# A change to a kernel

A Trainium2 kernel in raw Bass. Each change is traced through the code before it is run; then its result is given, and at the end why.

## The inputs

From the reference program:

~~~python
D_MODEL = 1024
BATCH = 1
SEQ = 512
DEPTH = 2
HEAD_DIM = 64
N_Q_HEADS = 8
N_KV_HEADS = 2
GQA_GROUP = N_Q_HEADS // N_KV_HEADS
WINDOW = 128
ROPE_THETA = 10000.0
RET_HEADS = 4
RET_QK_DIM = 128
RET_V_DIM = 2 * RET_QK_DIM
RET_CHUNK = 128
RET_THETA = 10000.0
D_FF = 4 * D_MODEL
EPS = 1e-6
ATT_Q = N_Q_HEADS * HEAD_DIM
ATT_KV = N_KV_HEADS * HEAD_DIM
RET_QK = RET_HEADS * RET_QK_DIM
RET_V = RET_HEADS * RET_V_DIM
SPLIT_SIZES = (ATT_Q, ATT_KV, ATT_KV, RET_QK, RET_QK, RET_V, RET_V, D_MODEL, D_MODEL)
W_IN = sum(SPLIT_SIZES)
SPLIT_POINTS = tuple(int(v) for v in np.cumsum(SPLIT_SIZES)[:-1])
GRID_W = 64
CTX_LEN = 256
D_MIX = D_MODEL
D_MLSTM = D_MIX // 2
D_NA = D_MIX - D_MLSTM
H_MLSTM = D_MLSTM // HEAD_DIM
H_NA = D_NA // HEAD_DIM
N_GATE = 4 * H_MLSTM
D_IN = 4 * D_MLSTM + 3 * D_NA + N_GATE
MLSTM_CHUNK = 64
NA_ROWS_MAX = 8
NA_COLS = 16
D_FF_2 = 4 * D_MODEL
N_MOD = 6
ROPE_BASE = 10000.0
F_BIAS_LO = 3.0
F_BIAS_HI = 6.0
_drawn_inputs = setup_inputs
def setup_inputs(seed=0):
    out = dict(first_inputs(seed))
    for name, value in second_inputs(seed + 1).items():
        if name != "x":
            out[name + "_2"] = value
    return out
def setup_inputs(seed=0):
    import zlib
    import numpy as np
    out = dict(_drawn_inputs(seed))
    spreads = {}
    factors = {'sinks': 6.938,
     'norm1_g_2': 5.777,
     'mlstm_norm_g_2': 8.0,
     'rpb_2': 8.0,
     'norm2_g_2': 4.381,
     'final_g_2': 2.844}
    for name, (base, spread) in spreads.items():
        noise = np.random.default_rng([zlib.crc32(name.encode()), seed]).standard_normal(out[name].shape)
        drawn = base * np.exp(spread * noise) if base else spread * noise
        out[name] = jnp.asarray(drawn.astype(out[name].dtype))
    for name, factor in factors.items():
        out[name] = (out[name] * factor).astype(out[name].dtype)
    return out
~~~

## The kernel

This version passes the check below. Parts that the changes do not touch are left out, as marked.

~~~python
P = 128
D_MODEL, SEQ, DEPTH = 1024, 512, 2
KT = D_MODEL // P
TT = SEQ // P
D_FF = 4 * D_MODEL
QUARTERS = D_FF // D_MODEL
EPS = 1e-6
HEAD = 64
WINDOW = 128
ATT_HEADS, ATT_GROUPS = 8, 2
ATT_Q, ATT_KV = 512, 128
RET_HEADS, RET_QK, RET_V = 4, 128, 256
CTX = 256
ALL = CTX + SEQ
ST = ALL // P
CT = CTX // P
GRID_W, GRID_ROWS, NA_COLS, NA_ROWS = 64, 8, 16, 8
H2 = 8
NMOD = 6
RING, RAW = 4, 2
# ... lines 21 to 49 left out
    at = np.cumsum([0, ATT_Q, ATT_KV, ATT_KV, RET_HEADS * RET_QK, RET_HEADS * RET_QK,
                    RET_HEADS * RET_V, RET_HEADS * RET_V, D_MODEL])
# ... lines 52 to 64 left out
        rows = np.concatenate(pair)
# ... lines 66 to 120 left out
def hybrid_then_dit(nc, dram, out):
# ... lines 122 to 124 left out
    F, R = mybir.dt.float32, mybir.dt.float32r
    ALU, ACT, AX = mybir.AluOpType, mybir.ActivationFunctionType, mybir.AxisListType
    ds = bass.ds
    KB = 1024
    BASE = 16512
    def sb(name, at, shape, dt=F):
        return nc.alloc_sbuf_tensor_at(name, [P, *shape], dt, offset=BASE + int(at))
    x = sb("x", 0, [KT, SEQ])
    w_raw = sb("w_raw", 24 * KB, [RAW, KT * P])
    w_hi = sb("w_hi", 32 * KB, [RING, KT * P], R)
    w_lo = sb("w_lo", 48 * KB, [RING, KT * P], R)
    h_hi = sb("h_hi", 64 * KB, [KT, SEQ], R)
    h_lo = sb("h_lo", 88 * KB, [KT, SEQ], R)
    CONST = 112 * KB
    c0 = sb("c0", CONST, [3 * P])
    ident, ones, swap_half = c0[:, 0:P], c0[:, P:2 * P], c0[:, 2 * P:3 * P]
# ... lines 141 to 158 left out
    DYN = 135 * KB
# ... lines 160 to 191 left out
    c_hi = sb("c_hi", 64 * KB, [KT, ALL], R)
    c_lo = sb("c_lo", 88 * KB, [KT, ALL], R)
    C2 = 2 * SEQ + 2 * P + GRID_W
    c2 = sb("c2", CONST + 1536, [C2])
    rope_cos, rope_sin = c2[:, 0:SEQ], c2[:, SEQ:2 * SEQ]
    causal = [c2[:, 2 * SEQ:2 * SEQ + P], c2[:, 2 * SEQ + P:2 * SEQ + 2 * P]]
    col_mask = c2[:, 2 * SEQ + 2 * P:C2]
    GATE = CONST + 1536 + 4 * C2
# ... lines 200 to 208 left out
    sq_2 = sb("sq_2", DYN + 48 * KB, [2, ALL])
    hf_2 = sb("hf_2", DYN + 54 * KB, [2, ALL])
    diag_2 = sb("diag_2", DYN + 60 * KB, [ST, P])
    qn = sb("qn", DYN, [4, ALL])
    kn = sb("kn", DYN + 12 * KB, [4, ALL])
# ... lines 214 to 241 stand in the diff
    cx_spill = nc.dram_tensor("cx_spill", [P, KT, CTX], F, kind="Internal").ap()
    m_spill = nc.dram_tensor("m_spill", [2, H2, ALL], F, kind="Internal").ap()
    RET_COL = [0, 512, 896, 1152, 1280]
    ctx = ExitStack()
    with ctx:
        ps = ctx.enter_context(nc.psum_tensor("ps", [P, 8, SEQ], F))
# ... lines 248 to 254 left out
        hi_ready, lo_ready, chunk_used = sem("hi_ready"), sem("lo_ready"), sem("chunk_used")
        bank_read = [sem(f"bank_read{j}") for j in range(RING)]
# ... lines 257 to 277 left out
        units = [(n, g, i) for n in range(TT) for g in range(ATT_GROUPS) for i in range(2)]
        cx_loaded, c2_loaded, xf_done, spilled, reloaded = sem("cx_loaded"), sem("c2_loaded"), sem("xf_done"), sem("spilled"), sem("reloaded")
        mod_ready, gain_ready = sem("mod_ready"), sem("gain_ready")
        z_ready, zrot_ready, ztok_ready, rope_part, rope_2 = sem("z_ready"), sem("zrot_ready"), sem("ztok_ready"), sem("rope_part"), sem("rope_2")
# ... lines 282 to 284 left out
        ns_ready, nsx_done, nsc_done, nmx_done, nneg_ready = sem("ns_ready"), sem("nsx_done"), sem("nsc_done"), sem("nmx_done"), sem("nneg_ready")
        nexp_done, nrec_done, np_ready, npt_ready = sem("nexp_done"), sem("nrec_done"), sem("np_ready"), sem("npt_ready")
        npt_copied, npv_ready, nhi_ready, nlo_ready = sem("npt_copied"), sem("npv_ready"), sem("nhi_ready"), sem("nlo_ready")
# ... lines 288 to 293 left out
        G_VN, G_GATE, G_QM, G_VM, G_OM, G_OUT2, G_UP = 2, 3, 4, 6, 7, 8, 10
        START_2 = DEPTH * G1
        X, C = slice(CTX, ALL), slice(0, CTX)
# ... lines 297 to 303 stand in the diff
            return list(range(t, CT)) if t < CT else list(range(CT)) + list(range(t, ST))
        def gw_layout(first):
            at, runs, where = 0, [[] for _ in range(ST)], {}
# ... lines 307 to 344 left out
        def _(pe):
# ... lines 346 to 405 left out
                def scores(u):
                    n, g, i = units[u]
                    rows = slice(g * HEAD, (g + 1) * HEAD)
                    keys = slice(max(n - 1, 0) * P, (n + 1) * P)
                    wide = keys.stop - keys.start
                    for e in range(2):
                        last = nc.tensor.matmul(ps[:, u % 2, e * 2 * P:e * 2 * P + wide], aq[rows, 2 * i + e, n * P:(n + 1) * P],
                                                ak[rows, keys], start=True, stop=True)
                    last.then_inc(sc_ready, 1)
                def weighted(u):
                    n, g, i = units[u]
                    pe.wait_ge(pt_copied, l * N_ATT + (u + 1))
                    if u >= 2:
                        pe.wait_ge(olo_ready, l * N_ATT + (u - 1))
                    first = 0 if n else 1
                    for b in range(first, 2):
                        last = nc.tensor.matmul(ps[g * HEAD:(g + 1) * HEAD, 4 + u % 2, 0:2 * P],
                                                av[:, n - 1 + b, g * HEAD:(g + 1) * HEAD], pt_sb[:, u % 2, b, :, :],
                                                start=(b == first), stop=(b == 1))
                    last.then_inc(pv_ready, 1)
# ... lines 426 to 542 left out
            def chunk_2(g, j, hi, lo, need_ctx=True, pads=0):
                arrive(g, j, pads)
                for k in range(KT):
                    last = blocks_2(j, k, hi(k), lo(k), need_ctx)
# ... lines 547 to 605 stand in the diff
                for t in range(ST):
                    bank = ps[:, 0, t * P:(t + 1) * P] if t < TT else ps[:, 1, (t - TT) * P:(t - TT + 1) * P]
                    last = nc.tensor.transpose(bank, key_w[:, t * P:(t + 1) * P], ident)
                last.then_inc(key_ready, 1)
                pe.wait_ge(key_copied, L + 1)
                def scores(h):
                    rows = slice(h % 2 * HEAD, h % 2 * HEAD + HEAD)
# ... lines 613 to 622 stand in the diff
                    b = 4 + 2 * (h % 2)
                    pe.wait_ge(mg_ready, L * N_UNITS + (h + 1) * ST)
                    if h >= 2:
# ... lines 626 to 640 left out
                for f in range(4):
                    for t in range(first, ST):
                        bank = ps[:, 2 * f + 1, t * P:(t + 1) * P] if t < CT else ps[:, 2 * f, (t - CT) * P:(t - CT + 1) * P]
# ... lines 644 to 646 left out
            for L in range(DEPTH):
                need_ctx = L + 1 < DEPTH
                first = 0 if need_ctx else CT
                g0 = START_2 + L * G2
                nz = L * 16
# ... lines 652 to 654 left out
                with pe.Fori(0, G_VN) as i:
                    for j in range(RING):
                        normed(g0 + i, j)
# ... lines 658 to 680 stand in the diff
                    pe.wait_ge(bank_read[j], g0 + G_OM + 3)
                mlstm(L, first)
                pe.wait_ge(ylo_ready, L * 4 + 4)
                y_hi = lambda k: ym_hi[:, k, :] if k < 4 else yn_hi[:, k - 4, :]
# ... lines 685 to 703 left out
        def _(act):
            def split(g, j):
                act.wait_ge(chunk_used, g * RING + (j + 1))
                act.wait_ge(raw_ready[j % RAW], g * 32 + 16 * (RING // RAW + 1 + j // RAW))
                nc.scalar.activation(w_hi[:, j, :], w_raw[:, j % RAW, :], ACT.Copy).then_inc(hi_ready, 1)
# ... lines 709 to 839 left out
            def norm_2(n, first, m, L, col, read=None):
                for k in range(KT):
# ... lines 842 to 849 left out
                    nc.scalar.activation(sq_2[:, k % 2, X], x[:, k, :], ACT.Square).then_inc(sq_ready, 1)
                act.wait_ge(sq_used, n * KT + KT)
                nc.scalar.activation(rms[:, 0, first:ST], ps[:, 4, first:ST], ACT.Sqrt, bias=eps[:, 0:1], scale=1.0 / D_MODEL).then_inc(std_ready, 1)
                if m is None:
                    return
                for k in range(KT):
                    act.wait_ge(hf_ready, m * KT + (k + 1))
                    at = L * ADA + col + k
                    if first == 0:
                        nc.scalar.activation(c_hi[:, k, C], hf_2[:, k % 2, C], ACT.Identity, bias=mod[:, 1, at:at + 1])
                    nc.scalar.activation(c_hi[:, k, X], hf_2[:, k % 2, X], ACT.Identity, bias=mod[:, 0, at:at + 1]).then_inc(hhi_ready, 1)
# ... lines 861 to 912 stand in the diff
                nc.scalar.activation(cum_f[f, :], cum_f[f, :], ACT.Exp).then_inc(gate_a, 1)
                act.wait_ge(gate_a, L * 3 + 1)
                nc.scalar.activation(cum_f[f, :], cum_f[f, :], ACT.Ln, bias=ones[f, 0:1]).then_inc(gate_a, 1)
            def gate_rows_end(L):
                act.wait_ge(gate_v, L * 9 + 9)
                for d in range(2):
                    act.dma_start(m_spill[d, :, :], run_m[32 * d:32 * d + H2, :]).then_inc(m_stored, 16)
                nc.scalar.activation(key_w[64:P, :], key_w[64:P, :], ACT.Exp, scale=-1.0).then_inc(gate_a, 1)
            def mlstm(L, first):
                runs, where = gw_layout(first)
                last_row = first * P
# ... lines 924 to 930 stand in the diff
                nc.scalar.activation(key_t[:, 0:TT, :], ps[:, 0, :].rearrange("p (t c) -> p t c", t=TT), ACT.Copy)
                nc.scalar.activation(key_t[:, TT:ST, :], ps[:, 1, 0:CTX].rearrange("p (t c) -> p t c", t=CT), ACT.Copy).then_inc(key_copied, 1)
                act.wait_ge(key_copied, L + 1)
                for h in range(H2):
                    act.wait_ge(m_loaded[h % 2], (L * 4 + h // 2 + 1) * 16)
                    act.wait_ge(mdiag_ready, L * H2 + h + 1)
                    for s in range(ST):
                        for d, t0, t1, at in runs[s]:
                            for a, b in ((t0, s), (s + 1, t1)) if t0 <= s < t1 else ((t0, t1),):
                                if a < b:
                                    last = nc.scalar.activation(gw[:, h % 2, at + (a - t0) * P:at + (b - t0) * P], m_row[:, h % 2, d, a * P:b * P], ACT.Exp,
                                                                bias=key_t[:, s, 32 * d + h:32 * d + h + 1], scale=-1.0)
                            if t0 <= s < t1:
                                one = gw[:, h % 2, at + (s - t0) * P:at + (s - t0 + 1) * P]
# ... lines 945 to 965 left out
            for L in range(DEPTH):
                need_ctx = L + 1 < DEPTH
# ... lines 968 to 971 left out
                act.dma_start(x_spill, x[:, :, :]).then_inc(spilled, 16)
                act.dma_start(cx_spill, cx[:, :, :]).then_inc(spilled, 16)
                for t, dst in enumerate((qn, kn)):
                    for j in range(RING):
                        act.wait_ge(chunk_used, (g0 + t) * RING + (j + 1))
                        nc.scalar.activation(dst[:, j, C], ps[:, 4 + j, 0:CTX], ACT.Copy)
                        nc.scalar.activation(dst[:, j, X], ps[:, j, :], ACT.Copy).then_inc(bank_read[j], 1)
                        split(g0 + t, j)
# ... lines 980 to 1002 stand in the diff
                    nc.scalar.activation(om[:, j, C], ps[:, 4 + j, 0:CTX], ACT.Tanh, scale=0.5)
                    nc.scalar.activation(om[:, j, X], ps[:, j, :], ACT.Tanh, scale=0.5).then_inc(bank_read[j], 1)
                    split(g0 + G_OM, j)
# ... lines 1006 to 1011 left out
                with act.Fori(0, QUARTERS) as q:
                    with act.Fori(0, 2) as i:
                        g = g0 + q * 4 + i + G_UP
                        for j in range(RING):
                            act.wait_ge(chunk_used, g * RING + (j + 1))
# ... lines 1017 to 1027 left out
        def _(dve):
# ... lines 1029 to 1031 left out
            def norm(n):
# ... lines 1033 to 1037 left out
                def lower(k):
                    dve.wait_ge(hhi_ready, n * KT + (k + 1))
                    nc.vector.tensor_tensor(h_lo[:, k, :], tmp[:, k % 2, :], h_hi[:, k, :].bitcast(F), ALU.subtract).then_inc(hlo_ready, 1)
# ... lines 1041 to 1057 left out
            with dve.Fori(0, DEPTH) as l:
# ... lines 1059 to 1205 left out
                with dve.Fori(0, QUARTERS) as q:
# ... lines 1207 to 1224 left out
                    with dve.Fori(0, 2) as i:
                        g = g0 + q * 4 + i + (G_MLP + 2)
                        for j in range(RING):
                            dve.wait_ge(chunk_used, g * RING + (j + 1))
                            one = x[:, ds(i * 4 + j, 1), :].rearrange("p o t -> p (o t)")
# ... lines 1230 to 1244 left out
            def modulated(n, first, m, L, gain, col):
# ... lines 1246 to 1251 left out
                parts = ((C, cx, 1, ps[:, 6, 0:CTX]), (X, x, 0, ps[:, 5, :]))[1 if first else 0:]
                def lower(k):
                    dve.wait_ge(hhi_ready, m * KT + (k + 1))
                    at = L * ADA + col + k
                    for part, stream, v, bank in parts:
                        last = nc.vector.scalar_tensor_tensor(c_lo[:, k, part], hf_2[:, k % 2, part], mod[:, v, at:at + 1],
                                                              c_hi[:, k, part].bitcast(F), ALU.add, ALU.subtract)
                    last.then_inc(hlo_ready, 1)
                for k in range(KT):
                    if k >= 2:
                        dve.wait_ge(hlo_ready, m * KT + (k - 1))
                    for part, stream, v, bank in parts:
                        last = nc.vector.scalar_tensor_tensor(hf_2[:, k % 2, part], stream[:, k, :], gain_2[:, v, k:k + 1], bank, ALU.mult, ALU.mult)
                    last.then_inc(hf_ready, 1)
# ... lines 1266 to 1275 stand in the diff
                dve.wait_ge(gate_v, L * 9 + 1)
                nc.vector.tensor_tensor(cum_f[f, :], cum_f[f, :], gates[f, :], ALU.min).then_inc(gate_v, 1)
            def gate_sums(L):
                fw, bw, both, f = slice(0, 32), slice(32, 64), slice(0, 64), slice(64, P)
                back_c = (bw, slice(CTX - 1, None, -1))
                def scans(dst, first_op, second_op, one, src, step):
                    n = CTX
                    nc.vector.tensor_tensor_scan(dst[fw, :], one(fw, ALL), src[fw, :], 0.0, first_op, second_op)
                    nc.vector.tensor_tensor_scan(dst[bw, C][:, ::-1], one(bw, n), src[bw, C][:, ::-1], 0.0, first_op, second_op).then_inc(gate_v, 1)
                    dve.wait_ge(gate_v, L * 9 + step)
                    nc.vector.tensor_tensor_scan(dst[bw, X][:, ::-1], one(bw, SEQ), src[bw, X][:, ::-1], dst[bw, 0:1], first_op, second_op).then_inc(gate_v, 1)
                    dve.wait_ge(gate_v, L * 9 + step + 1)
                dve.wait_ge(gate_a, L * 3 + 2)
                nc.vector.scalar_tensor_tensor(run_m[both, :], gates[f, :], 0.0, cum_f[f, :], ALU.min, ALU.subtract).then_inc(gate_v, 1)
                dve.wait_ge(gate_v, L * 9 + 3)
                scans(cum_f, ALU.mult, ALU.add, lambda rows, n: ones[rows, 0:1].broadcast_to([32, n]), run_m, 4)
                nc.vector.tensor_tensor(key_w[both, :], gates[both, :], cum_f[both, :], ALU.subtract).then_inc(gate_v, 1)
                dve.wait_ge(gate_v, L * 9 + 6)
# ... lines 1294 to 1317 stand in the diff
                                                ALU.add).then_inc(bias_ready, 1)
# ... lines 1319 to 1328 stand in the diff
                    nc.vector.tensor_reduce(tiny[:, u % 2, 3:4], sn[:, u % 2, 0:wide], AX.X, ALU.max).then_inc(nmx_done, 1)
                    dve.wait_ge(nmx_done, base + (u + 1))
# ... lines 1331 to 1343 stand in the diff
                        dve.wait_ge(mpv_ready, L * H2 + (h - 1))
                    for s in range(first, ST):
                        for d in range(2):
# ... lines 1347 to 1350 left out
                def scored(h):
                    for s in range(ST):
                        n = h * ST + s
                        dve.wait_ge(mw_ready, L * N_UNITS + (n + 1))
                        dve.wait_ge(ms_ready, L * N_UNITS + (n + 1))
# ... lines 1356 to 1411 left out
                def lower(f):
                    dve.wait_ge(yhi_ready, L * 4 + (f + 1))
                    nc.vector.tensor_tensor(ym_lo[:, f, lo:ALL], yu[:, f, lo:ALL], ym_hi[:, f, lo:ALL].bitcast(F), ALU.subtract).then_inc(ylo_ready, 1)
# ... lines 1415 to 1423 left out
            def add_to_stream(g, j, k, at, need_ctx):
                dve.wait_ge(chunk_used, g * RING + (j + 1))
                if need_ctx:
                    one = cx[:, ds(k, 1), :].rearrange("p o t -> p (o t)")
                    nc.vector.scalar_tensor_tensor(one, ps[:, 4 + j, 0:CTX], mod[:, 1, ds(k + at, 1)], one, ALU.mult, ALU.add)
                one = x[:, ds(k, 1), :].rearrange("p o t -> p (o t)")
                nc.vector.scalar_tensor_tensor(one, ps[:, j, :], mod[:, 0, ds(k + at, 1)], one, ALU.mult, ALU.add).then_inc(bank_read[j], 1)
            dve.wait_ge(ada_used, DEPTH * (ADA // 3) + 1)
            for v in range(2):
                nc.vector.tensor_tensor(mod[:, v, :], mod[:, v, :], vec[:, V_BADA:V_BADA + DEPTH * ADA], ALU.add).then_inc(mod_ready, 1)
# ... lines 1434 to 1438 left out
            for L in range(DEPTH):
                need_ctx = L + 1 < DEPTH
                first = 0 if need_ctx else CT
# ... lines 1442 to 1472 stand in the diff
                mlstm(L, first)
                dve.wait_ge(reloaded, (L + 1) * 32)
                with dve.Fori(0, 2) as i:
# ... lines 1476 to 1479 left out
                with dve.Fori(0, QUARTERS) as q:
                    with dve.Fori(0, 2) as i:
                        g = g0 + q * 4 + i + G_UP
                        def hidden_lower_2(j):
                            done = q * KT + i * 4 + ((DEPTH + L) * N_MLP + j + 1)
                            dve.wait_ge(uhi_ready, done)
                            one = (slice(None), ds(i * 4 + j, 1), slice(lo, ALL))
                            nc.vector.tensor_tensor(u2_lo[one].rearrange("p o t -> p (o t)"), hf_2[:, j % 2, lo:ALL],
                                                    u2_hi[one].rearrange("p o t -> p (o t)").bitcast(F), ALU.subtract).then_inc(ulo_ready, 1)
# ... lines 1489 to 1510 left out
    key, query = p[:, None], p[None, :]
# ... lines 1512 to 1559 left out
~~~

## The check

Each version is built for the chip and then run in the instruction-level simulator with its race detector on. The run must end, and the outputs must be finite and agree with the reference within bounds. A version can fail by a data race, a semaphore race, a deadlock, NaN or inf, wrong values, a read of memory that it has not written, or a refusal by the build. The simulator fills memory that was never written with NaN and refuses most reads of bytes that still belong to an earlier tile.

## Change 1, to the kernel above

~~~diff
--- before.py
+++ after.py
@@ -214,28 +214,28 @@
     yn_hi = sb("yn_hi", DYN, [4, ALL], R)
     yn_lo = sb("yn_lo", DYN + 12 * KB, [4, ALL], R)
     vn = sb("vn", DYN + 24 * KB, [ST, H2 * HEAD])
-    bias = sb("bias", DYN + 36 * KB, [2, (2 * NA_ROWS - 2) * GRID_W])
-    sn = sb("sn", DYN + 43 * KB, [2, ALL])
-    pn = sb("pn", DYN + 49 * KB, [2, ALL])
-    zn = sb("zn", DYN + 55 * KB, [2, ALL])
-    qm = sb("qm", DYN + 24 * KB, [4, ALL])
-    km = sb("km", DYN + 36 * KB, [4, ALL])
-    ym_hi = sb("ym_hi", DYN + 24 * KB, [4, ALL], R)
-    ym_lo = sb("ym_lo", DYN + 36 * KB, [4, ALL], R)
-    vm = sb("vm", DYN + 48 * KB, [ST, H2, HEAD + 1])
-    OM = DYN + 48 * KB + 4 * ST * H2 * (HEAD + 1)
-    om = sb("om", OM, [4, ALL])
-    assert OM + 12 * KB <= 207 * KB + 512
+    vm = sb("vm", DYN + 36 * KB, [ST, H2, HEAD + 1])
+    OM = DYN + 36 * KB + 4 * ST * H2 * (HEAD + 1)
+    AFTER = OM + 12 * KB
+    bias = sb("bias", AFTER, [2, (2 * NA_ROWS - 2) * GRID_W])
+    sn = sb("sn", GATE + 3 * KB, [2, ALL])
+    pn = [sb("pn0", AFTER + 7 * KB, [ALL]), sb("pn1", GATE + 9 * KB, [ALL])]
     zm = sb("zm", OM, [2, ALL])
     rope_a = sb("rope_a", OM + 6 * KB, [SEQ])
     rope_b = sb("rope_b", OM + 8 * KB, [SEQ])
+    qm = sb("qm", 0, [4, ALL])
+    km = sb("km", 12 * KB, [4, ALL])
+    om = sb("om", OM, [4, ALL])
+    hs = sb("hs", DYN + 24 * KB, [ST, H2, HEAD])
+    m_row = sb("m_row", AFTER, [2, 2, ALL])
+    hq = sb("hq", AFTER, [ST, H2, HEAD])
+    assert AFTER + 12 * KB <= 207 * KB + 512
     PAIRS = 42
     gw = sb("gw", 64 * KB, [2, PAIRS * P])
-    m_row = sb("m_row", 12 * KB, [2, 2, ALL])
-    hs = sb("hs", 0, [ST, H2, HEAD])
     hb = sb("hb", 106 * KB, [ST, HEAD])
-    hq = sb("hq", 12 * KB, [ST, H2, HEAD])
     yu = sb("yu", 64 * KB, [4, ALL])
+    ym_hi = sb("ym_hi", 76 * KB, [4, ALL], R)
+    ym_lo = sb("ym_lo", 88 * KB, [4, ALL], R)
     u2_hi = sb("u2_hi", DYN, [KT, ALL], R)
     u2_lo = sb("u2_lo", DYN + 24 * KB, [KT, ALL], R)
     x_spill = nc.dram_tensor("x_spill", [P, KT, SEQ], F, kind="Internal").ap()
@@ -297,7 +297,19 @@
         FIRST_MOD = 2 * DEPTH
         N_UNITS = H2 * ST
         def natt_units(need_ctx):
-            return [(h, c, t) for h in range(H2) for c, n in ((0, TT), (1, CT if need_ctx else 0)) for t in range(n)]
+            return [(h, c, t) for c, n in ((0, TT), (1, CT if need_ctx else 0)) for h in range(H2) for t in range(n)]
+        M_TILES = 12
+        def place(u, need_ctx):
+            return u if need_ctx else 3 * (u // 2) + u % 2
+        def tiles_after(u, units, need_ctx, late):
+            after = place(u + 1, need_ctx) if u + 1 < len(units) else 4 * M_TILES + late + 1
+            return [c for c in range(M_TILES) if place(u, need_ctx) <= 4 * c + 3 + late < after]
+        N_FILLS = 2 * H2 * TT + H2 * CT
+        def fills_before(u, units):
+            return sum(1 if c else 2 for h, c, t in units[:u])
+        def group_end(u, units):
+            h, c, t = units[u]
+            return c * H2 + h if t + 1 == (CT if c else TT) else None
         def key_tiles(d, t):
             if d == 0:
                 return list(range(t + 1))
@@ -547,59 +559,94 @@
                 last.then_inc(chunk_used, 1 + pads)
             def normed(g, j, need_ctx=True, pads=0):
                 chunk_2(g, j, lambda k: c_hi[:, k, :], lambda k: c_lo[:, k, :], need_ctx, pads)
-            def to_tokens(j, z, n):
+            def to_tokens(j, n, x_bank, c_bank):
                 pe.wait_ge(z_ready, n + 1)
                 for t in range(ST):
-                    bank = ps[:, 4 + j, t * P:(t + 1) * P] if t < CT else ps[:, j, (t - CT) * P:(t - CT + 1) * P]
-                    last = nc.tensor.transpose(bank, z[:, j % 2, t * P:(t + 1) * P], ident)
+                    bank = ps[:, c_bank, t * P:(t + 1) * P] if t < CT else ps[:, x_bank, (t - CT) * P:(t - CT + 1) * P]
+                    last = nc.tensor.transpose(bank, zm[:, j % 2, t * P:(t + 1) * P], ident)
                 last.then_inc(ztok_ready, 1)
-            def turn(j, n):
-                pe.wait_ge(z_ready, n + 1)
-                nc.tensor.matmul(ps[:, j, :], swap_half, zm[:, j % 2, X], start=True, stop=True).then_inc(zrot_ready, 1)
-            def neighborhood(L, need_ctx):
-                units, base = natt_units(need_ctx), L * N_UNITS
+            def neighborhood(L, need_ctx, g0):
+                units, base, nz = natt_units(need_ctx), L * N_UNITS, L * 16 + 4
                 def scores(u):
                     h, c, t = units[u]
-                    rows, s = slice(h % 2 * HEAD, h % 2 * HEAD + HEAD), 2 * (u % 2)
+                    rows = slice(h % 2 * HEAD, h % 2 * HEAD + HEAD)
                     if u >= 2:
                         pe.wait_ge(nneg_ready, base + (u - 1))
+                    if u >= 1:
+                        pe.wait_ge(nsc_done, base + u)
                     at = (0 if c else CTX) + t * P
                     query = qn[rows, h // 2, at:at + P]
                     if not c:
-                        nc.tensor.matmul(ps[:, s, :], query, kn[rows, h // 2, X], start=True, stop=True)
-                    nc.tensor.matmul(ps[:, s + 1, 0:CTX], query, kn[rows, h // 2, C], start=True, stop=True).then_inc(ns_ready, 1)
-                def by_key(u):
+                        nc.tensor.matmul(ps[:, 3 + u % 2, :], query, kn[rows, h // 2, X], start=True, stop=True)
+                    nc.tensor.matmul(ps[:, 5, 0:CTX], query, kn[rows, h // 2, C], start=True, stop=True).then_inc(ns_ready, 1)
+                def by_key(u, part):
                     h, c, t = units[u]
+                    if part == 0 and c:
+                        return
+                    fills = fills_before(u, units) + (part if not c else 0)
                     pe.wait_ge(np_ready, base + (u + 1))
-                    if u >= 1:
-                        pe.wait_ge(npt_copied, base + u)
-                    if not c:
-                        for s in range(TT):
-                            nc.tensor.transpose(ps[:, 4, s * P:(s + 1) * P], sn[:, u % 2, CTX + s * P:CTX + (s + 1) * P], ident)
-                    for s in range(CT):
-                        last = nc.tensor.transpose(ps[:, 5, s * P:(s + 1) * P], sn[:, u % 2, s * P:(s + 1) * P], ident)
+                    if fills:
+                        pe.wait_ge(npt_copied, L * N_FILLS + fills)
+                    for s in range(TT if part == 0 else CT):
+                        at = s * P + (CTX if part == 0 else 0)
+                        last = nc.tensor.transpose(ps[:, 6, s * P:(s + 1) * P], sn[:, u % 2, at:at + P], ident)
                     last.then_inc(npt_ready, 1)
                 def weighted(u):
                     h, c, t = units[u]
                     rows = slice(h % 2 * HEAD, h % 2 * HEAD + HEAD)
-                    pe.wait_ge(npt_copied, base + (u + 1))
-                    if h >= 1 and (c, t) == (0, 0):
-                        pe.wait_ge(nlo_ready, L * H2 + h)
+                    pe.wait_ge(npt_copied, L * N_FILLS + fills_before(u + 1, units))
+                    if c * H2 + h >= 2 and t == 0:
+                        pe.wait_ge(nlo_ready, L * (2 * H2) + c * H2 + h - 1)
                     keys = CT if c else ST
                     for s in range(keys):
-                        last = nc.tensor.matmul(ps[rows, 6 + c, t * P:(t + 1) * P], vn[:, s, h * HEAD:(h + 1) * HEAD],
-                                                pn[:, u % 2, s * P:(s + 1) * P], start=(s == 0), stop=(s == keys - 1))
+                        last = nc.tensor.matmul(ps[rows, 7, t * P:(t + 1) * P], vn[:, s, h * HEAD:(h + 1) * HEAD],
+                                                pn[u % 2][:, s * P:(s + 1) * P], start=(s == 0), stop=(s == keys - 1))
                     last.then_inc(npv_ready, 1)
+                def parts(c, a, b):
+                    g, j = g0 + G_QM + c // RING, c % RING
+                    if a == 0:
+                        pe.wait_ge(lo_ready, g * RING + j + 1)
+                        pe.wait_ge(bank_read[(j + 2) % RING], g + (3 if j >= 2 else 2))
+                    if a == KT:
+                        pe.wait_ge(bank_read[(j + 3) % RING], g + (3 if j >= 1 else 2))
+                    for i in range(a, b):
+                        k = i % KT
+                        w = slice(k * P, (k + 1) * P)
+                        part, bank = (X, ps[:, c % 2, :]) if i < KT else (C, ps[:, 2, 0:CTX])
+                        nc.tensor.matmul(bank, w_hi[:, j, w], c_hi[:, k, part], start=(k == 0), stop=False)
+                        nc.tensor.matmul(bank, w_hi[:, j, w], c_lo[:, k, part], start=False, stop=False)
+                        last = nc.tensor.matmul(bank, w_lo[:, j, w], c_hi[:, k, part], start=False, stop=(k == KT - 1))
+                    if b == 2 * KT:
+                        last.then_inc(chunk_used, 1)
+                def finish(c):
+                    if c < 2 * RING:
+                        pe.wait_ge(z_ready, nz + c + 1)
+                        nc.tensor.matmul(ps[:, c % 2, :], swap_half, zm[:, c % 2, X], start=True, stop=True).then_inc(zrot_ready, 1)
+                    else:
+                        to_tokens(c, nz + c, c % 2, 2)
                 scores(0)
                 scores(1)
-                for u in range(len(units)):
-                    by_key(u)
-                    if u + 2 < len(units):
-                        scores(u + 2)
-                    if u >= 1:
-                        weighted(u - 1)
+                at = {place(u, need_ctx): u for u in range(len(units))}
+                for c in range(M_TILES):
+                    for q in range(4):
+                        u = at.get(4 * c + q)
+                        parts(c, 4 * q, 4 * q + 2)
+                        if u is not None:
+                            by_key(u, 0)
+                            if u + 2 < len(units):
+                                scores(u + 2)
+                        parts(c, 4 * q + 2, 4 * q + 4)
+                        if u is not None:
+                            by_key(u, 1)
+                            if u >= 1:
+                                weighted(u - 1)
+                        if q == 0 and c:
+                            finish(c - 1)
                 weighted(len(units) - 1)
-                pe.wait_ge(nlo_ready, L * H2 + H2)
+                finish(M_TILES - 1)
+                pe.wait_ge(nlo_ready, L * (2 * H2) + group_end(len(units) - 1, units) + 1)
+                for j in range(RING):
+                    pe.wait_ge(bank_read[j], g0 + G_VM + 3)
             def mlstm(L, first):
                 runs, where = gw_layout(first)
                 pe.wait_ge(gate_a, L * 3 + 3)
@@ -613,10 +660,11 @@
                     for s in range(ST):
                         n = h * ST + s
                         b = 2 * (n % 2)
+                        t0 = max(first, CT if s >= CT else 0)
                         if n >= 2:
                             pe.wait_ge(mg_ready, L * N_UNITS + (n - 1))
                         key = km[rows, h // 2, s * P:(s + 1) * P]
-                        nc.tensor.matmul(ps[:, b, first * P:SEQ], key, qm[rows, h // 2, first * P:SEQ], start=True, stop=True)
+                        nc.tensor.matmul(ps[:, b, t0 * P:SEQ], key, qm[rows, h // 2, t0 * P:SEQ], start=True, stop=True)
                         nc.tensor.matmul(ps[:, b + 1, 0:ALL - SEQ], key, qm[rows, h // 2, SEQ:ALL],
                                          start=True, stop=True).then_inc(ms_ready, 1)
                 def results(h):
@@ -658,23 +706,12 @@
                 for j in range(RING):
                     normed(g0 + G_VN, j)
                     if j > 0:
-                        to_tokens(j - 1, zn, nz + j - 1)
-                to_tokens(3, zn, nz + 3)
+                        to_tokens(j - 1, nz + j - 1, j - 1, 4 + j - 1)
+                to_tokens(3, nz + 3, 3, 7)
                 normed(g0 + G_GATE, 0, pads=3)
                 for j in range(RING):
                     pe.wait_ge(bank_read[j], g0 + G_GATE + 3)
-                neighborhood(L, need_ctx)
-                with pe.Fori(0, 2) as i:
-                    for j in range(RING):
-                        normed(g0 + i + G_QM, j)
-                        if j > 0:
-                            turn(j - 1, i * 4 + (nz + 4 + j - 1))
-                    turn(3, i * 4 + (nz + 7))
-                for j in range(RING):
-                    normed(g0 + G_VM, j)
-                    if j > 0:
-                        to_tokens(j - 1, zm, nz + 12 + j - 1)
-                to_tokens(3, zm, nz + 15)
+                neighborhood(L, need_ctx, g0)
                 for j in range(RING):
                     normed(g0 + G_OM, j)
                 for j in range(RING):
@@ -861,52 +898,66 @@
             def z_slot(g, j):
                 act.wait_ge(chunk_used, g * RING + (j + 1))
                 act.wait_ge(bank_read[(j + 2) % RING], g + (3 if j >= 2 else 2))
-            def copy_out(g, j, z):
+            def copy_out(g, j, x_bank, c_bank):
                 z_slot(g, j)
-                nc.scalar.activation(z[:, j % 2, C], ps[:, 4 + j, 0:CTX], ACT.Copy)
-                nc.scalar.activation(z[:, j % 2, X], ps[:, j, :], ACT.Copy).then_inc(z_ready, 1)
+                nc.scalar.activation(zm[:, j % 2, C], ps[:, c_bank, 0:CTX], ACT.Copy)
+                nc.scalar.activation(zm[:, j % 2, X], ps[:, x_bank, :], ACT.Copy).then_inc(z_ready, 1)
                 split(g, j)
             def load_bias(L, h):
                 act.dma_start(bias[:, h % 2, :], dram["rpb"][L, h, :, :]).then_inc(bias_loaded[h % 2], 16)
-            def neighborhood(L, need_ctx):
+            def neighborhood(L, need_ctx, g0):
                 units, base = natt_units(need_ctx), L * N_UNITS
-                per = len(units) // H2
                 def context_scores(u):
                     act.wait_ge(ns_ready, base + (u + 1))
                     if u >= 2:
-                        act.wait_ge(npt_ready, base + (u - 1))
-                    nc.scalar.activation(sn[:, u % 2, C], ps[:, 2 * (u % 2) + 1, 0:CTX], ACT.Copy, scale=HEAD ** -0.5).then_inc(nsc_done, 1)
+                        act.wait_ge(npt_ready, L * N_FILLS + fills_before(u - 1, units))
+                    nc.scalar.activation(sn[:, u % 2, C], ps[:, 5, 0:CTX], ACT.Copy, scale=HEAD ** -0.5).then_inc(nsc_done, 1)
                 def by_key(u):
-                    act.wait_ge(npt_ready, base + (u + 1))
                     if u >= 2:
                         act.wait_ge(npv_ready, base + (u - 1))
+                    n = L * N_FILLS + fills_before(u, units)
                     if not units[u][1]:
-                        nc.scalar.activation(pn[:, u % 2, X], ps[:, 4, :], ACT.Copy)
-                        nc.scalar.activation(pn[:, u % 2, C], ps[:, 5, 0:CTX], ACT.Copy).then_inc(npt_copied, 1)
-                    else:
-                        nc.scalar.activation(pn[:, u % 2, C], ps[:, 5, 0:CTX], ACT.Copy).then_inc(npt_copied, 1)
-                def upper(h):
+                        act.wait_ge(npt_ready, n + 1)
+                        nc.scalar.activation(pn[u % 2][:, X], ps[:, 6, :], ACT.Copy).then_inc(npt_copied, 1)
+                        n += 1
+                    act.wait_ge(npt_ready, n + 1)
+                    nc.scalar.activation(pn[u % 2][:, C], ps[:, 6, 0:CTX], ACT.Copy).then_inc(npt_copied, 1)
+                def upper(u):
+                    h, c, t = units[u]
                     rows = slice(h % 2 * HEAD, h % 2 * HEAD + HEAD)
-                    act.wait_ge(npv_ready, base + (h + 1) * per)
-                    if need_ctx:
-                        nc.scalar.activation(yn_hi[rows, h // 2, C], ps[rows, 7, 0:CTX], ACT.Copy)
-                    nc.scalar.activation(yn_hi[rows, h // 2, X], ps[rows, 6, :], ACT.Copy).then_inc(nhi_ready, 1)
-                    if h + 2 < H2:
+                    act.wait_ge(npv_ready, base + (u + 1))
+                    part = C if c else X
+                    nc.scalar.activation(yn_hi[rows, h // 2, part], ps[rows, 7, 0:part.stop - part.start], ACT.Copy).then_inc(nhi_ready, 1)
+                    if not c and h + 2 < H2:
                         load_bias(L, h + 2)
+                def take(c):
+                    g, j = g0 + G_QM + c // RING, c % RING
+                    if c >= 2 * RING:
+                        copy_out(g, j, c % 2, 2)
+                        return
+                    z_slot(g, j)
+                    nc.scalar.activation((qm, km)[c // RING][:, j, C], ps[:, 2, 0:CTX], ACT.Copy)
+                    nc.scalar.activation(zm[:, j % 2, X], ps[:, c % 2, :], ACT.Copy).then_inc(z_ready, 1)
+                    split(g, j)
+                act.wait_ge(spilled, (L + 1) * 32)
                 context_scores(0)
                 for u in range(len(units)):
                     wide = CTX if units[u][1] else ALL
-                    if u + 1 < len(units):
-                        context_scores(u + 1)
                     act.wait_ge(nneg_ready, base + (u + 1))
                     nc.scalar.activation(sn[:, u % 2, 0:wide], sn[:, u % 2, 0:wide], ACT.Exp, bias=tiny[:, u % 2, 0:1],
                                          accum_out=tiny[:, u % 2, 1:2]).then_inc(nexp_done, 1)
                     if u >= 1:
                         by_key(u - 1)
-                    if u >= 2 and (u - 1) % per == 0:
-                        upper((u - 2) // per)
+                    if u + 1 < len(units):
+                        context_scores(u + 1)
+                    if u >= 2 and group_end(u - 2, units) is not None:
+                        upper(u - 2)
+                    for c in tiles_after(u, units, need_ctx, 0 if need_ctx else 1):
+                        if c + 1 < M_TILES:
+                            take(c)
                 by_key(len(units) - 1)
-                upper(H2 - 1)
+                take(M_TILES - 1)
+                upper(len(units) - 1)
             def gate_rows(L):
                 f = slice(64, P)
                 act.wait_ge(gate_v, L * 9 + 2)
@@ -924,7 +975,6 @@
                 def load_maxima(h):
                     act.dma_start(m_row[:, h % 2, :, :], m_spill[:, h, :].rearrange("d (o t) -> o d t", o=1).broadcast_to([P, 2, ALL])).then_inc(m_loaded[h % 2], 16)
                 act.wait_ge(m_stored, (L + 1) * 32)
-                act.wait_ge(spilled, (L + 1) * 32)
                 load_maxima(0)
                 load_maxima(1)
                 act.wait_ge(key_ready, L + 1)
@@ -980,23 +1030,14 @@
                 load_bias(L, 0)
                 load_bias(L, 1)
                 for j in range(RING):
-                    copy_out(g0 + G_VN, j, zn)
+                    copy_out(g0 + G_VN, j, j, 4 + j)
                 split(g0 + G_GATE, 0)
                 for j in range(1, RING):
                     act.sem_inc(bank_read[j], 1)
                     split(g0 + G_GATE, j)
-                neighborhood(L, need_ctx)
+                neighborhood(L, need_ctx, g0)
                 gate_rows(L)
-                for t, dst in enumerate((qm, km)):
-                    for j in range(RING):
-                        z_slot(g0 + t + G_QM, j)
-                        nc.scalar.activation(dst[:, j, C], ps[:, 4 + j, 0:CTX], ACT.Copy)
-                        nc.scalar.activation(zm[:, j % 2, X], ps[:, j, :], ACT.Copy).then_inc(z_ready, 1)
-                        split(g0 + t + G_QM, j)
-                    if t == 0:
-                        gate_rows_end(L)
-                for j in range(RING):
-                    copy_out(g0 + G_VM, j, zm)
+                gate_rows_end(L)
                 act.wait_ge(bank_read[3], g0 + G_VM + 3)
                 for j in range(RING):
                     act.wait_ge(chunk_used, (g0 + G_OM) * RING + (j + 1))
@@ -1266,10 +1307,13 @@
                     if k >= 1:
                         lower(k - 1)
                 lower(KT - 1)
-            def tokens(g, j, n, dst):
+            def tokens(j, n, dst, x_bank, c_bank):
                 dve.wait_ge(ztok_ready, n + 1)
-                nc.vector.tensor_copy(dst[0], ps[:, 4 + j, 0:CTX].rearrange("p (t d) -> p t d", t=CT))
-                nc.vector.tensor_copy(dst[1], ps[:, j, :].rearrange("p (t d) -> p t d", t=TT)).then_inc(bank_read[j], 1)
+                for one, bank, n in ((dst[0], ps[:, c_bank, 0:CTX], CT), (dst[1], ps[:, x_bank, :], TT)):
+                    form = "p (t d) -> p t d" if len(one.shape) == 3 else "p (t h d) -> p t h d"
+                    more = {} if len(one.shape) == 3 else {"h": 2}
+                    last = nc.vector.tensor_copy(one, bank.rearrange(form, t=n, **more))
+                last.then_inc(bank_read[j], 1)
             def gate_rows(L):
                 f = slice(64, P)
                 nc.vector.tensor_scalar(cum_f[f, :], gates[f, :], -1.0, None, ALU.mult).then_inc(gate_v, 1)
@@ -1294,24 +1338,38 @@
                 same = {ALL: lambda r: key_w[r, :], CTX: lambda r: key_w[r, C][:, ::-1], SEQ: lambda r: key_w[r, X][:, ::-1]}
                 scans(run_m, ALU.max, ALU.max, lambda rows, n: same[n](rows), key_w, 7)
                 nc.vector.tensor_tensor(key_w[f, :], cum_f[both, :], run_m[both, :], ALU.add).then_inc(gate_v, 1)
-            def neighborhood(L, need_ctx):
+            def neighborhood(L, need_ctx, g0):
                 units, base = natt_units(need_ctx), L * N_UNITS
-                per = len(units) // H2
                 def normalised(u):
                     wide = CTX if units[u][1] else ALL
                     dve.wait_ge(nexp_done, base + (u + 1))
                     nc.vector.reciprocal(tiny[:, u % 2, 2:3], tiny[:, u % 2, 1:2]).then_inc(nrec_done, 1)
                     dve.wait_ge(nrec_done, base + (u + 1))
                     nc.vector.tensor_scalar(sn[:, u % 2, 0:wide], sn[:, u % 2, 0:wide], tiny[:, u % 2, 2:3], None, ALU.mult).then_inc(np_ready, 1)
-                def lower(h):
-                    rows = slice(h % 2 * HEAD, h % 2 * HEAD + HEAD)
-                    dve.wait_ge(nhi_ready, L * H2 + (h + 1))
-                    if need_ctx:
-                        nc.vector.tensor_tensor(yn_lo[rows, h // 2, C], ps[rows, 7, 0:CTX], yn_hi[rows, h // 2, C].bitcast(F), ALU.subtract)
-                    nc.vector.tensor_tensor(yn_lo[rows, h // 2, X], ps[rows, 6, :], yn_hi[rows, h // 2, X].bitcast(F), ALU.subtract).then_inc(nlo_ready, 1)
+                def lower(u):
+                    h, c, t = units[u]
+                    rows, part = slice(h % 2 * HEAD, h % 2 * HEAD + HEAD), C if c else X
+                    dve.wait_ge(nhi_ready, L * (2 * H2) + group_end(u, units) + 1)
+                    nc.vector.tensor_tensor(yn_lo[rows, h // 2, part], ps[rows, 7, 0:part.stop - part.start],
+                                            yn_hi[rows, h // 2, part].bitcast(F), ALU.subtract).then_inc(nlo_ready, 1)
+                def take(c):
+                    n, j, g = L * 8 + c, c % RING, g0 + G_QM + c // RING
+                    if c >= 2 * RING:
+                        tokens(j, L * 8 + 4 + j, [vm[:, s, 2 * j:2 * j + 2, 0:HEAD] for s in (slice(0, CT), slice(CT, ST))], c % 2, 2)
+                        return
+                    dve.wait_ge(z_ready, L * 16 + 5 + c)
+                    if n:
+                        dve.wait_ge(rope_2, n)
+                    nc.vector.tensor_tensor(rope_a[:, :], zm[:, j % 2, X], rope_cos, ALU.mult).then_inc(rope_part, 1)
+                    dve.wait_ge(zrot_ready, n + 1)
+                    nc.vector.tensor_tensor(rope_b[:, :], ps[:, c % 2, :], rope_sin, ALU.mult).then_inc(bank_read[j], 1)
+                    dve.wait_ge(rope_part, n + 1)
+                    dve.wait_ge(bank_read[j], g + 3)
+                    nc.vector.tensor_tensor((qm, km)[c // RING][:, j, X], rope_a[:, :], rope_b[:, :], ALU.add).then_inc(rope_2, 1)
+                nc.vector.memset(vm[:, :, :, HEAD:HEAD + 1], 1.0)
                 for u, (h, c, t) in enumerate(units):
                     wide = CTX if c else ALL
-                    if (c, t) == (0, 0):
+                    if c == 0 and t == 0:
                         table = bias[:, h % 2, :].rearrange("p (e k) -> p e k", k=GRID_W)
                         dve.wait_ge(bias_loaded[h % 2], (L * 4 + h // 2 + 1) * 16)
                         nc.vector.tensor_tensor(table, table, col_mask.rearrange("p (o k) -> p o k", o=1).broadcast_to([P, 2 * NA_ROWS - 2, GRID_W]),
@@ -1319,10 +1377,10 @@
                         dve.wait_ge(bias_ready, L * H2 + h + 1)
                     dve.wait_ge(ns_ready, base + (u + 1))
                     if u >= 2:
-                        dve.wait_ge(npt_ready, base + (u - 1))
+                        dve.wait_ge(npt_ready, L * N_FILLS + fills_before(u - 1, units))
                     if not c:
                         at = (NA_ROWS - 2 - 2 * t) * GRID_W
-                        nc.vector.scalar_tensor_tensor(sn[:, u % 2, X], ps[:, 2 * (u % 2), :], HEAD ** -0.5, bias[:, h % 2, at:at + SEQ],
+                        nc.vector.scalar_tensor_tensor(sn[:, u % 2, X], ps[:, 3 + u % 2, :], HEAD ** -0.5, bias[:, h % 2, at:at + SEQ],
                                                        ALU.mult, ALU.add).then_inc(nsx_done, 1)
                         dve.wait_ge(nsx_done, L * (H2 * TT) + h * TT + t + 1)
                     dve.wait_ge(nsc_done, base + (u + 1))
@@ -1331,13 +1389,16 @@
                     nc.vector.tensor_scalar(tiny[:, u % 2, 0:1], tiny[:, u % 2, 3:4], -1.0, None, ALU.mult).then_inc(nneg_ready, 1)
                     if u >= 1:
                         normalised(u - 1)
-                    if u >= 2 and (u - 1) % per == 0:
-                        lower((u - 2) // per)
+                    if u >= 2 and group_end(u - 2, units) is not None:
+                        lower(u - 2)
+                    for i in tiles_after(u, units, need_ctx, 2 if need_ctx else 3):
+                        if i + 1 < M_TILES:
+                            take(i)
                 normalised(len(units) - 1)
-                lower(H2 - 1)
+                take(M_TILES - 1)
+                lower(len(units) - 1)
             def mlstm(L, first):
                 runs, where = gw_layout(first)
-                dve.wait_ge(spilled, (L + 1) * 32)
                 def diagonals(h):
                     dve.wait_ge(m_loaded[h % 2], (L * 4 + h // 2 + 1) * 16)
                     if h >= 2:
@@ -1442,31 +1503,15 @@
                 g0 = START_2 + L * G2
                 modulated(FIRST_MOD + 1 + 2 * L, 0, FIRST_MOD + 2 * L, L, V_N1, 0)
                 for j in range(RING):
-                    tokens(g0 + G_VN, j, L * 8 + j, [vn[:, s, j * P:(j + 1) * P] for s in (slice(0, CT), slice(CT, ST))])
+                    tokens(j, L * 8 + j, [vn[:, s, j * P:(j + 1) * P] for s in (slice(0, CT), slice(CT, ST))], j, 4 + j)
                 dve.wait_ge(chunk_used, (g0 + G_GATE) * RING + 1)
                 b = vec[:, V_BG + L:V_BG + L + 1]
                 nc.vector.tensor_scalar(gates[:, C], ps[:, 4, 0:CTX], b, None, ALU.add)
                 nc.vector.tensor_scalar(gates[:, X], ps[:, 0, :], b, None, ALU.add).then_inc(bank_read[0], 1)
                 dve.wait_ge(bank_read[0], g0 + G_GATE + 3)
+                neighborhood(L, need_ctx, g0)
                 gate_rows(L)
-                neighborhood(L, need_ctx)
                 gate_sums(L)
-                for t, dst in enumerate((qm, km)):
-                    for j in range(RING):
-                        n, g = t * RING + j, g0 + t + G_QM
-                        dve.wait_ge(z_ready, L * 16 + (5 + n))
-                        if L or n:
-                            dve.wait_ge(rope_2, L * 8 + n)
-                        nc.vector.tensor_tensor(rope_a[:, :], zm[:, j % 2, X], rope_cos, ALU.mult).then_inc(rope_part, 1)
-                        dve.wait_ge(zrot_ready, L * 8 + (n + 1))
-                        nc.vector.tensor_tensor(rope_b[:, :], ps[:, j, :], rope_sin, ALU.mult).then_inc(bank_read[j], 1)
-                        dve.wait_ge(rope_part, L * 8 + (n + 1))
-                        dve.wait_ge(bank_read[j], g + 3)
-                        nc.vector.tensor_tensor(dst[:, j, X], rope_a[:, :], rope_b[:, :], ALU.add).then_inc(rope_2, 1)
-                nc.vector.memset(vm[:, :, :, HEAD:HEAD + 1], 1.0)
-                for j in range(RING):
-                    tokens(g0 + G_VM, j, L * 8 + 4 + j,
-                           [vm[:, s, 2 * j:2 * j + 2, 0:HEAD].rearrange("p t h d -> p t h d") for s in (slice(0, CT), slice(CT, ST))])
                 for j in range(RING):
                     dve.wait_ge(bank_read[j], g0 + G_OM + 3)
                     nc.vector.tensor_scalar(om[:, j, :], om[:, j, :], 0.5, 0.5, ALU.mult, ALU.add).then_inc(om_half, 1)
~~~

### Trace

1. Hunks in order.
- Buffers: `zn` goes. `qm`, `km` move to 0 and 12 KB; `sn` and `pn1` go to `GATE`+3 and +9 KB; `vm`, `OM`, `bias`, `pn0`, `m_row`, `hq`, `hs`, `ym_hi`, `ym_lo` move.
- Helpers: X units of all heads first, then C units; `place`, `tiles_after`, `fills_before`, `group_end`.
- PE: 12 q/k/v projection tiles interleave with neighborhood units. Banks: 0,1 tile X; 2 tile C; 3,4 and 5 scores; 6 transposes; 7 results.
- PE `mlstm`: `t0` narrows the first score matmul.
- ACT: `copy_out`, `take`, two fills of bank 6, `upper` per group, `spilled` wait moved, gate rows afterwards.
- DVE: `tokens`, `take`, `lower` per group, `memset` of `vm` moved, `gate_rows` after neighborhood, `spilled` wait removed.

2. Space. `DYN` = 138240. `vm` = 6·8·65·4 = 12480 bytes, so `OM` = 138240+36864+12480 = 187584, `AFTER` = 199872, end 212160, limit 212480: 320 bytes spare. `bias` takes 7168 bytes, and `pn0` ends at `AFTER`+10 KB. `GATE` = 114688+1536+5376 = 121600; `pn1` ends at 133888, below `DYN`. The tensors at `GATE` are left out; `gates` must survive there, and that placement is not guessed.

3. Do `qm`/`km` overwrite x before its spill? ACT runs `act.wait_ge(spilled, (L + 1) * 32)` before any `take`. DVE writes `qm` X only after `z_ready`, which ACT increments after that wait. Closed. Reload of x is left out; it formerly had to follow reads of `hs` and `hq` in the same bytes, which come after the last q/k reads.

4. Does `yn_hi` (over `qn`) destroy queries of the later C units? X groups write `yn_hi[rows, h//2, X]` and `yn_lo` X only. C units read `qn` and `kn` at C only: `kn[rows, h // 2, C]`. X units of that head are finished by `npv_ready`. C is overwritten after its own group. Closed.

5. `zm` spans `DYN`+48.19 to +54.19 KB, over `sq_2` and the start of `hf_2`. ACT writes it after `chunk_used` of VN; those chunks consumed c_hi and c_lo, hence all reads of `hf_2`. `bias` covers part of `diag_2`, whose user is left out; its DMA is issued after the qn/kn chunks. `m_row` over `bias`/`pn0`: loading waits `m_stored`, after DVE's `gate_v` 9, after the last `lower`, after the last `npv_ready`.

6. `ym_hi`, `ym_lo` at 76–100 KB lie in `gw` (64–106 KB). They are written from `yu`, which follows results of all eight heads, so head 7's `gw` reads are over. The next c_hi/c_lo writes need the norm of x, which needs `chunk_used` of every output chunk reading ym. Closed.

7. Counts. `bank_read` reaches g+3 after group g. Tile c=0: g = g0+4, waits `bank_read[2]` ≥ g+2 = g0+6, the value after GATE; `a == KT` waits `bank_read[3]` alike. Tile 5 (j=1): bank 1 was tile 3's, `bank_read[3]` ≥ g+2; bank 2 was tile 4's, `bank_read[0]` ≥ g+3. Tile 11: `bank_read[1]` and `[2]` ≥ g+3. Right. `z_ready` = L·16+4+c+1, and DVE uses L·16+5+c. Fills: 2·32+16 = 80 = `N_FILLS`. `nlo_ready` steps 16 in layer 0 and 8 in layer 1, with base L·16. `nsx_done` still follows h·4+t because only X units raise it.

8. Deadlock with context. ACT takes c after u=4c+3, DVE after u=4c+5. For `take(c)` ACT needs PE at q=3 of tile c: for an X unit `by_key(4c+3,0)` needs `np` from DVE's iteration 4c+4, which needs `context_scores(4c+4)`, done in ACT iteration 4c+3 before `take`. `scores(4c+5)` needs `nsc_done` of 4c+4, the same call. PE then runs `by_key(4c+4,1)`, which for an X unit needs ACT's first fill in iteration 4c+5, after the take, and reaches `finish(c)`. DVE's `normalised(4c+4)` precedes its `take(c)`. PE's wait at `a == KT` of tile c+1 follows `by_key(4c+5)`, which already needed DVE iteration 4c+6. No cycle.

9. Without context, places are 0,1,3,4,6,7,... ACT takes 0,1,2 after u=3,5,8; DVE after 4,7,9; this repeats by 8 units per 3 tiles. Tile 0: `scores(4)` needs `nsc_done` of 3, ACT iteration 2. Tile 1 q0: `by_key(3,1)` needs ACT iteration 4, after `take(0)`, whose chunk is complete. Tile 2: PE passes `by_key(7,1)` needing ACT iteration 8 `by_key(7)`, before `take(2)`; DVE iteration 8 needs only `take(1)`, fed by `finish(1)` at tile 2 q0. Last: tile 11 q2 needs DVE `take(10)` in iteration 31, fed by `finish(10)` at q0, and unit 30's fills from ACT iteration 31. PE reaches `by_key(31,0)` afterwards. `take(11)` on both engines stands after the loop. No cycle.

10. Can one buffer be reused early? Bank 5: PE waits `nsc_done` ≥ base+u. Banks 3,4: `nneg_ready` of u−2. Bank 6: every fill waits all earlier `npt_copied`. `pn[u % 2]`: `npv_ready` of u−2. `sn`: `fills_before(u - 1, units)` covers units through u−2. Bank 2: PE starts C of tile c after DVE released c−1, and `finish(c-1)` is issued earlier; ACT's reading precedes `z_ready`.

11. Bank 7: does PE write the next head while ACT or DVE reads the former? Yes, `weighted` now waits only for group G−2. Group 8 (C, head 0) waits 7 `nlo_ready`, so group 6, the same rows, is released. Adjacent groups use partitions 0–63 and 64–127, different quadrants. The Trainium skill's PSUM page says that different quadrants of one bank may be accessed together, and that a start matmul clears only written quadrants. No fault follows.

12. Gate order: DVE's last `lower` waits ACT's last `upper`, hence all `sn`/`pn1` reads, before `gate_rows` writes. ACT runs `gate_rows`, giving `gate_a` 2, then `gate_rows_end` on `gate_v` 9; DVE runs `gate_sums` between. No circular wait.

13. `tokens`: the vm destination is [P,t,2,64] and the source rearranges with h=2 to the same shape; vn has three dims and takes the other form. The `memset` of `vm` ones falls on old u2_lo and 192 bytes of `sq_2`, both consumed. `om` writes wait `bank_read[3]` ≥ g0+G_VM+3, after all `zm` and rope reads.

14. `t0`: for s ≥ 2, are columns 0–255 still needed? `key_tiles` for t < CT visits only s < CT, in either direction as printed, so no run there has t < 2. The consuming lines are partly left out.

15. Weighing: no fault is found on the printed lines. The riskiest new access is PE writing bank 7 beside ACT and DVE reads. It is closed by `pe.wait_ge(nlo_ready, L * (2 * H2) + c * H2 + h - 1)` together with the quadrant rule. Residual risk lies in the unseen placement at `GATE` and the reload. The forecast is a pass.

Verdict before the run: it passes the check (chance of passing: 79 in 100).

### Result

The version passed the check.

## Why change 1 passed

A near version deadlocked:

~~~text
DeadlockException: Deadlock detected!
simulate(): machine quiescent with 53 timeline(s) still parked — deadlock:
  core 0 I-12031: parked on SemWait { wait: SyncWait { sync_type: semaphore, id: 113, ant_name: Some("chunk_used"), wait_mode: sem_ge_imm, wait_value: Some(396), wait_reg: None }, receive_overhead_ns: 4 }
  core 0 I-16178: parked on SemWait { wait: SyncWait { sync_type: semaphore, id: 183, ant_name: Some("ztok_ready"), wait_mode: sem_ge_imm, wait_value: Some(16), wait_reg: None }, receive_overhead_ns: 7 }
[cut]
~~~

From that version to this one:

~~~diff
--- before.py
+++ after.py
@@ -954,6 +954,8 @@
                         upper(u - 2)
                     for c in tiles_after(u, units, need_ctx, 0 if need_ctx else 1):
-                        take(c)
+                        if c + 1 < M_TILES:
+                            take(c)
                 by_key(len(units) - 1)
+                take(M_TILES - 1)
                 upper(len(units) - 1)
             def gate_rows(L):
~~~

The riskiest place is tile 11 in the layer without context. There `place(31)` = 46, so unit 31 sits at q=2, and the last `parts` of tile 11 comes only at q=3. Between them PE runs `by_key(31, 1)`, whose `pe.wait_ge(npt_copied, L * N_FILLS + fills)` needs unit 31's first fill copied. ACT makes that copy in `by_key(len(units) - 1)`, after its loop.

`tiles_after(31, ...)` with late 1 contains 11, since 46 <= 48 < 50. The near version therefore called `take(11)` inside iteration 31, ahead of that copy. ACT waited for the chunk, and PE could not finish the chunk without ACT. `if c + 1 < M_TILES:` and `take(M_TILES - 1)` after `by_key` break the cycle.

The message fits. `ztok_ready` 16 is L·8+4+3+1 with L=1: DVE waiting for tile 11. `chunk_used` 396 is a multiple of 4, as `g * RING + (j + 1)` gives for j=3; it is likely ACT's `z_slot`. PE's own wait is cut from the message.

With context, unit 47 is a C unit at q=3. Its `by_key(47, 0)` returns, and the chunk ends before `by_key(47, 1)`, so by the code the old order would not lock there. The rule comes from the code: an in-order engine must not wait on work that needs its own later instruction.

On a chip. No chip run of this version is shown, and a pass in the simulator leaves that open.

The trace in hindsight. The forecast was right. Step 9 decided it: it computes the layer without context separately and closes on "`take(11)` on both engines stands after the loop", exactly what the near version lacked on ACT. It does not spell out the cycle that this order avoids, and step 15 ranks bank 7 as the riskiest access instead. Steps 2, 3, 5, 6 and 14 rest partly on left-out lines: the tensors at `GATE`, the reload of x, the user of `diag_2`, the `yu` and `gw` users, and the consumers of the scores. The passing run settles those doubts for the simulator only.

To carry over. When tiles are interleaved with units on several in-order engines, walk the last tile separately for each unit spacing, and check that no engine waits for a chunk whose producer first needs that engine's later copy.
